# A change to a kernel

A Trainium2 kernel in raw Bass. Each change is traced through the code before it is run; then its result is given, and at the end why.

## The inputs

From the reference program:

~~~python
D_MODEL = 1024
BATCH = 1
SEQ = 2048
DEPTH = 1
SSM_HEADS = 16
SSM_HEAD_DIM = 64
SSM_INNER = SSM_HEADS * SSM_HEAD_DIM
SSM_GROUPS = 4
SSM_HEADS_PER_GROUP = SSM_HEADS // SSM_GROUPS
SSM_STATE = 128
SSM_CONV = 4
SSM_CHUNK = 128
SSM_CONV_DIM = SSM_INNER + 2 * SSM_GROUPS * SSM_STATE
ATTN_HEAD_DIM = 64
ATTN_SLOTS = 8
ATTN_PATTERNS = ((128, 1), (512, 4), (2048, 16))
ATTN_GROUPS = len(ATTN_PATTERNS)
ATTN_Q_WIDTH = ATTN_GROUPS * ATTN_SLOTS * ATTN_HEAD_DIM
ATTN_KV_WIDTH = ATTN_SLOTS * ATTN_HEAD_DIM
ATTN_BLOCK = 128
SC_WIDTH = 512
SC_CONV = 3
N_BRANCH = 3
NORM_EPS = 1e-6
SPLITS = (
    SSM_INNER,
    SSM_CONV_DIM,
    SSM_HEADS,
    ATTN_Q_WIDTH,
    ATTN_KV_WIDTH,
    ATTN_KV_WIDTH,
    ATTN_KV_WIDTH,
    SC_WIDTH,
    SC_WIDTH,
    SC_WIDTH,
    SC_WIDTH,
    N_BRANCH * D_MODEL,
)
IN_WIDTH = sum(SPLITS)
SPLIT_OFFSETS = tuple(int(o) for o in np.cumsum(SPLITS)[:-1])
kernel_name = "hybrid_ssd_dilated_attn_shortconv"
def setup_inputs(seed: int = 0) -> dict:
    key = jax.random.key(seed)
    ks = jax.random.split(key, 16)
    def nrm(k, shape, scale):
        return jax.random.normal(k, shape, jnp.float32) * scale
    x = nrm(ks[0], (BATCH, SEQ, D_MODEL), 1.0)
    norm_pre = 1.0 + nrm(ks[1], (DEPTH, D_MODEL), 0.05)
    norm_post = 1.0 + nrm(ks[2], (DEPTH, D_MODEL), 0.05)
    w_in = nrm(ks[3], (DEPTH, D_MODEL, IN_WIDTH), D_MODEL ** -0.5)
    ssm_conv_w = nrm(ks[4], (DEPTH, SSM_CONV, SSM_CONV_DIM), SSM_CONV ** -0.5)
    ssm_conv_b = nrm(ks[5], (DEPTH, SSM_CONV_DIM), 0.01)
    dt0 = jnp.exp(jax.random.uniform(ks[6], (DEPTH, SSM_HEADS), jnp.float32,
                                     math.log(1e-3), math.log(1e-1)))
    dt_bias = dt0 + jnp.log(-jnp.expm1(-dt0))
    a_log = jnp.log(jax.random.uniform(ks[7], (DEPTH, SSM_HEADS), jnp.float32, 1.0, 16.0))
    d_skip = 1.0 + nrm(ks[8], (DEPTH, SSM_HEADS), 0.05)
    ssm_norm = 1.0 + nrm(ks[9], (DEPTH, SSM_INNER), 0.05)
    sc_conv_w = nrm(ks[10], (DEPTH, SC_CONV, SC_WIDTH), SC_CONV ** -0.5)
    p_ssm = nrm(ks[11], (DEPTH, SSM_INNER, D_MODEL), SSM_INNER ** -0.5)
    p_attn = nrm(ks[12], (DEPTH, ATTN_KV_WIDTH, D_MODEL), ATTN_KV_WIDTH ** -0.5)
    p_sc = nrm(ks[13], (DEPTH, SC_WIDTH, D_MODEL), SC_WIDTH ** -0.5)
    w_out = nrm(ks[14], (DEPTH, D_MODEL, D_MODEL), D_MODEL ** -0.5)
    return {"x": x, "norm_pre": norm_pre, "norm_post": norm_post, "w_in": w_in,
            "ssm_conv_w": ssm_conv_w, "ssm_conv_b": ssm_conv_b, "dt_bias": dt_bias,
            "a_log": a_log, "d_skip": d_skip, "ssm_norm": ssm_norm, "sc_conv_w": sc_conv_w,
            "p_ssm": p_ssm, "p_attn": p_attn, "p_sc": p_sc, "w_out": w_out}
def setup_inputs(seed=0):
    import zlib
    import numpy as np
    out = dict(_drawn_inputs(seed))
    spreads = {}
    factors = {'ssm_conv_b': 6.037, 'd_skip': 9.164}
    for name, (base, spread) in spreads.items():
        noise = np.random.default_rng([zlib.crc32(name.encode()), seed]).standard_normal(out[name].shape)
        drawn = base * np.exp(spread * noise) if base else spread * noise
        out[name] = __import__('jax').numpy.asarray(drawn.astype(out[name].dtype))
    for name, factor in factors.items():
        out[name] = (out[name] * factor).astype(out[name].dtype)
    return out
~~~

## The kernel

This version passes the check below. Parts that the changes do not touch are left out, as marked.

~~~python
from contextlib import ExitStack
import concourse.bass as bass
from concourse import mybir
F32 = mybir.dt.float32
F32R = mybir.dt.float32r
ALU = mybir.AluOpType
ACT = mybir.ActivationFunctionType
P = 128
SEQ, DM = 2048, 1024
KC = DM // P
TILES = SEQ // P
BANK = 512
# ... lines 13 to 15 left out
HALF = SEQ // 2
# ... lines 17 to 20 left out
SC = 512
# ... lines 22 to 28 left out
C_U = C_G + KV
C_B, C_C, C_GSC = C_U + SC, C_U + 2 * SC, C_U + 3 * SC
C_MERGE = C_U + 4 * SC
IN_W = C_MERGE + 3 * DM
class Scope:
    def __init__(self, nc, stack):
        self.nc, self.stack = nc, stack
        self.cleared = []
    def sb(self, name, shape, dt=F32):
        return self.stack.enter_context(self.nc.sbuf_tensor(name, shape, dt))
# ... lines 39 to 42 left out
    def cleared_sem(self, name):
        self.cleared.append(self.nc.alloc_semaphore(name=name))
        return self.cleared[-1]
    def clear(self):
        self.nc.clear_and_free_semaphores(self.cleared)
        self.nc.all_engine_barrier()
    def sems(self, name, n):
        return [self.sem(f"{name}{i}") for i in range(n)]
# ... lines 51 to 53 left out
def projection_stage(nc, w, d, h, wt, v, ident, eps):
    pairs = {"z": SSM // P // 2, "xbc": (C_DT - C_XBC) // P // 2, "q0": KV // P // 2, "q1": KV // P // 2,
             "q2": KV // P // 2, "kv": 2 * KV // P // 2, "g": KV // P // 2,
             "sc": 4 * SC // P // 2, "gates": 3 * DM // P // 2}
    base, n_pairs = {}, 0
    for kind, n in pairs.items():
        base[kind] = n_pairs
        n_pairs += n
# ... lines 62 to 70 stand in the diff
        bias_b, alog_b = s.sb("p_bias", [P, HEADS]), s.sb("p_alog", [P, HEADS])
        w_pre = s.sb("n_wpre", [P, DM])
        ssum, std, rstd = (s.sb(n, [P, 4]) for n in ("n_ssum", "n_std", "n_rstd"))
        acc = s.ps("p_acc", [P, 2, SEQ])
        x_sb = stage[:].rearrange("p a (b n) -> p (a b) n", n=DM)
        x_scaled, h_tok = (work[:, k].rearrange("p (b n) -> p b n", n=DM) for k in range(2))
        tr = acc[:, 1].rearrange("p (b n) -> p b n", n=DM)
        squared = raw[:, 1].rearrange("p c n -> p (c n)")
        dt_raw = work[:HEADS, 0]
        t0, t1, t2, t3 = (work[:, 1, j * TILES * HEADS:(j + 1) * TILES * HEADS] for j in range(4))
        ps_dt, ps_cs, ps_last = (acc[:, 1, at:at + TILES * HEADS] for at in (2 * BANK, 3 * BANK, 3 * BANK + TILES * HEADS))
        x_loaded, pre_loaded = cleared_sems("n_x_loaded", 4), cleared("n_pre_loaded")
# ... lines 83 to 88 left out
        raw_loaded = cleared_sems("p_raw_loaded", 2)
# ... lines 90 to 92 left out
        carried = cleared("p_carried")
        w_made = cleared_sems("p_w_made", 2)
# ... lines 95 to 97 left out
        conv_step = cleared("p_conv_step")
        q_hi_made = cleared("p_q_hi_r")
        hi_stored, lo_stored = cleared_sems("p_hi_stored", 2), cleared_sems("p_lo_stored", 2)
        conv_taken = cleared("p_conv_taken")
# ... lines 102 to 107 stand in the diff
            return h[half][:, bass.ds(n - TILES // 2 * half, 1), part].rearrange("p o c t -> p (o c) t")
        with nc.Block() as block:
            @block.sync
            def _(sp):
                def load(slot, use, col):
                    sp.wait_ge(w_made[slot], use + 1)
                    sp.dma_start(raw[:, slot], w["w_in"][0, :, bass.ds(col, P)].rearrange("(c p) n -> p c n", p=P)
                                 ).then_inc(raw_loaded[slot], 16)
# ... lines 116 to 123 left out
                with sp.Fori(0, TILES // 4 - 1) as i:
                    for k in range(4):
                        n = 4 * i + 4 + k
                        sp.wait_ge(scaled, n + 1)
                        sp.dma_start(x_sb[:, k], w["x"][0, bass.ds(n * P, P), :]).then_inc(x_loaded[k], 16)
# ... lines 129 to 148 left out
                with sp.Fori(0, SC // P) as f:
                    load(1, base["sc"] + 2 * f, C_U + P * f)
                    load(0, base["sc"] + 2 * f + 1, C_C + P * f)
                    load(1, base["sc"] + 2 * f + 1, C_B + P * f)
                    load(0, base["sc"] + 2 * f + 2, C_GSC + P * f)
                gates_done = pairs["gates"] // 3
                run("gates", C_MERGE, 0, gates_done)
                sp.wait_ge(sc_done, SC // P + 1)
                sp.dma_start(dt_raw, d["dt"][0:HEADS, :]).then_inc(dt_loaded, 16)
                for to, of in ((bias_b, "dt_bias"), (alog_b, "a_log"), (v["dskip"], "d_skip")):
# ... lines 159 to 164 stand in the diff
                    pool.sem_inc(w_made[k], 1)
                pool.sem_inc(h_made, 2)
                pool.memset(eps[:], EPS).then_inc(eps_ready, 1)
# ... lines 168 to 175 left out
                def split(slot, use, n):
                    pool.wait_ge(raw_loaded[slot], 16 * use + 16)
                    wait_alone(pool, acc_made[slot], use + 1, carried)
                    pool.tensor_copy(w_hi[:, slot], raw[:, slot]).then_inc(hi_ready, 1)
                    pool.wait_ge(hi_ready, n + 1)
                    pool.tensor_tensor(w_lo[:, slot], raw[:, slot], w_hi[:, slot], ALU.subtract
                                       ).then_inc(w_made[slot], 1)
# ... lines 183 to 192 left out
                pool.wait_ge(raw_loaded[1], 16 * n_pairs + 16)
                pool.tensor_copy(w_hi[:, 2], raw[:, 1]).then_inc(first_made, 1)
# ... lines 195 to 197 left out
            def _(pe):
# ... lines 199 to 208 left out
                def span_of(slot, t, chunks=range(KC)):
                    to = tiled(acc[:, slot, t * BANK:(t + 1) * BANK])
# ... lines 211 to 254 left out
            def _(act):
# ... lines 256 to 318 left out
                for g, (_, r) in enumerate(PATTERNS):
                    with act.Fori(0, pairs["q0"]) as i:
                        for k in range(2):
                            slot, use, n = 1 - k, base[f"q{g}"] + i + k, 2 * g + i
                            to = d["qs"][bass.ds(4 * g + 2 * i + k, 1)]
# ... lines 324 to 380 left out
            def _(dve):
# ... lines 382 to 442 left out
                with dve.Fori(0, SC // P) as f:
# ... lines 444 to 459 left out
                    dve.tensor_tensor(stage[:, 1], stage[:, 1], work[:, 0], ALU.mult).then_inc(sc_done, 1)
                tt, ts, stt = dve.tensor_tensor, dve.tensor_scalar, dve.scalar_tensor_tensor
# ... lines 462 to 464 left out
                tt(chunked(t0), chunked(ps_dt), every(bias_b[:]), ALU.add).then_inc(turn, 1)
# ... lines 466 to 475 left out
                tt(t2, t2, v["dt"][:], ALU.add).then_inc(turn, 1)
                dve.wait_ge(turn, 12)
                dve.reciprocal(t2, t2)
                tt(t3, t3, t1, ALU.mult).then_inc(turn, 1)
                dve.wait_ge(turn, 13)
                tt(t3, t3, t2, ALU.mult).then_inc(turn, 1)
# ... lines 482 to 488 left out
                tt(t0, ps_last, v["cs"][:], ALU.subtract).then_inc(turn, 1)
                dve.wait_ge(turn2, 2)
                tt(v["wdec"][:], v["dt"][:], t1, ALU.mult).then_inc(turn, 1)
        s.clear()
def ssd_gates_stage(nc, w, d, h, wt, v, ident, eps):
    PAIRS, UNITS, ITEMS = TILES // 2, 3 * DM // P, 6
    raw, w_hi, w_lo = wt["raw"], wt["w_hi"], wt["w_lo"]
# ... lines 496 to 502 stand in the diff
        norm_b = s.sb("s_norm", [P, SSM])
        b_tok = s.sb("s_btok", [P, GROUPS * STATE])
# ... lines 505 to 517 left out
        acc = s.ps("s_acc", [P, BANK])
        loaded, z_loaded, norm_loaded = s.sems("s_loaded", 2), s.sems("s_z_loaded", 2), s.sem("s_norm_loaded")
# ... lines 520 to 527 left out
        raw_loaded, w_hi_made, g_stored = s.sem("s_raw_loaded"), s.sem("s_whi_r"), s.sems("s_g_stored", 2)
# ... lines 529 to 538 left out
        w_made = s.sem("s_w_made")
# ... lines 540 to 542 left out
            return ap.rearrange("p (h q) -> p h q", q=HDIM)
        def spread(ap, n, width=HDIM):
            return ap.unsqueeze(2).to_broadcast([P, n, width])
# ... lines 546 to 554 stand in the diff
                    sp.dma_start(raw[:, 0], w["w_in"][0, :, bass.ds(C_MERGE + P * u, P)].rearrange(
                        "(c p) n -> p c n", p=P)).then_inc(raw_loaded, 16)
                def store_item(i, j):
                    sp.wait_ge(item_taken, ITEMS * i + j + 2)
                    sp.dma_start(d["gates"][bass.ds(3 * i + j // 2, 1), :, HALF + j % 2 * BANK:HALF + (j % 2 + 1) * BANK
                                            ].rearrange("o p t -> p (o t)"), g_out[:, j % 2]
                                 ).then_inc(g_stored[j % 2], 16)
                def chunks(i, last):
                    for k in range(2):
                        c = 2 * i + k
                        if not (last and k):
                            sp.wait_ge(y_made, 4 * c + 8)
                            load_chunk(c + 1, 1 - k)
                            load_unit(3 * i + 2 + k)
                        store_item(i, 3 * k)
                        store_item(i, 3 * k + 1)
                        if k and not last:
                            load_unit(3 * i + 4)
                        store_item(i, 3 * k + 2)
# ... lines 574 to 580 stand in the diff
                    chunks(i, False)
                chunks(PAIRS - 1, True)
                sp.wait_ge(stored, 16 * TILES + 16)
                for j in range(2):
                    sp.wait_ge(g_stored[j], 16 * UNITS + 16)
            @block.gpsimd
            def _(pool):
                def take_cs(c, k):
                    wait_alone(pool, y_made, 4 * c + 4, carried)
                    pool.tensor_copy(cs_now[:, k], cs[:, bass.ds(c * HEADS, HEADS)]).then_inc(cs_ready, 1)
                def split(u, slot):
                    pool.wait_ge(raw_loaded, 16 * u)
                    wait_alone(pool, item_made, 2 * u, carried)
                    pool.tensor_copy(w_hi[:, slot], raw[:, 0]).then_inc(w_hi_made, 1)
                    pool.wait_ge(w_hi_made, u)
                    pool.tensor_tensor(w_lo[:, slot], raw[:, 0], w_hi[:, slot], ALU.subtract).then_inc(w_made, 1)
                def chunks(i, last):
                    for k in range(2):
                        c = 2 * i + k
                        at = bass.ds(c * HEADS, HEADS)
# ... lines 601 to 614 left out
                        if k == 0:
                            split(3 * i + 2, 1)
                        elif not last:
                            split(3 * i + 3, 2)
                            split(3 * i + 4, 0)
                pool.sem_inc(xd_made, 1)
                pool.sem_inc(w_made, 1)
                pool.memset(xdt[:, SSM:], 0.0)
                pool.memset(state[:], 0.0).then_inc(state_made, 1)
                pool.tensor_copy(cs_now[:, 0], cs[:, :HEADS]).then_inc(cs_ready, 1)
                split(1, 0)
                with pool.Fori(0, PAIRS - 1) as i:
                    chunks(i, False)
                chunks(PAIRS - 1, True)
            @block.tensor
            def _(pe):
                pe.sem_inc(y_made, 8)
# ... lines 632 to 634 left out
                acc_tiled = acc[:].rearrange("p (n t) -> p n t", t=P)
                with pe.Fori(0, PAIRS) as i:
                    for k in range(2):
                        c = 2 * i + k
                        b_t, c_t = xbc_t[:, k, 8:12], xbc_t[:, k, 12:16]
                        def gates(half):
                            j, part = 3 * k + half // 2, half % 2
                            slot, first = (j // 2 + 2) % 3, 4 * (j % 2)
                            if part == 0:
                                if j % 2 == 0:
                                    pe.wait_ge(w_made, 3 * i + j // 2 + 1)
# ... lines 646 to 713 left out
                        for b in range(KC):
# ... lines 715 to 717 left out
            def _(act):
                act.sem_inc(decay_made, 2)
                act.sem_inc(fall_made, 2)
# ... lines 721 to 726 stand in the diff
                    for k in range(2):
                        c = 2 * i + k
                        def take_item(j):
                            act.wait_ge(item_made, ITEMS * i + j + 5)
                            act.wait_ge(g_stored[j % 2], 48 * i + 16 * (j // 2) + 16)
                            act.activation(g_out[:, j % 2], acc[:], ACT.Copy).then_inc(item_taken, 1)
# ... lines 733 to 743 left out
                        act.activation(x_tok[:], ps_x[:], ACT.Copy).then_inc(x_tok_ready, 1)
                        act.wait_ge(b_transposed, c + 1)
                        act.wait_ge(update_made, c + 1)
                        act.activation(b_tok[:], ps_m[:, :BANK], ACT.Copy).then_inc(b_tok_ready, 1)
# ... lines 748 to 763 left out
                        act.activation(y_out[:], ps_m[:].rearrange("p (b t) -> p b t", t=P), ACT.Copy
                                       ).then_inc(out_taken, 1)
            @block.vector
            def _(dve):
                dve.sem_inc(mix_made, 2)
                dve.sem_inc(y_taken, 2)
                dve.sem_inc(gated, 1)
                dve.wait_ge(norm_loaded, 16)
                tt, stt = dve.tensor_tensor, dve.scalar_tensor_tensor
                with dve.Fori(0, PAIRS) as i:
                    for k in range(2):
                        c = 2 * i + k
                        dve.wait_ge(cb_ready, c + 1)
                        tt(cbm[:], ps_m[:, BANK:].rearrange("p (g l) -> p g l", l=P),
# ... lines 778 to 784 left out
                        def take(g):
# ... lines 786 to 790 left out
                            tt(y[:, at], ps_y[:, g % 2, 0], y[:, at], ALU.add).then_inc(y_taken, 1)
# ... lines 792 to 801 left out
                        tt(y[:], y[:], xd[:], ALU.add).then_inc(skip_added, 1)
                        dve.wait_ge(skip_added, c + 1)
                        dve.wait_ge(z_transposed, c + 1)
                        tt(yg[:], ps_x[:], y[:], ALU.mult).then_inc(gated, 1)
                        dve.wait_ge(sdec_ready, c + 1)
                        dve.wait_ge(update_made, c + 2)
                        tt(state[:], ps_m[:], sdec[:], ALU.add).then_inc(state_made, 1)
# ... lines 809 to 818 left out
    for p, at, n in (("p_ssm", 0, 8), ("p_sc", 8, 4)):
        sp.dma_start(raw[:, at:at + n], w[p][0, :, :P].rearrange("(c p) n -> p c n", p=P)).then_inc(loaded, 16)
def attention_stage(nc, w, d, ident, raw, y_lo):
    NB, PAIRS = TILES, SLOTS // 2
    dil = [x[1] for x in PATTERNS]
    blocks = [[(r, n) for r in range(x) for n in range(SEQ // x // P)] for x in dil]
    steps = [(g, sl, b) for sl in range(2) for g in range(3) for b in range(0, NB, 2)]
    NS, NV = len(steps), 12
    SPAN = NB // 2
    HALF = (NS + NV) // 2
    stores = [1, dil[1], 1]
    with ExitStack() as stack:
# ... lines 831 to 891 left out
        with nc.Block() as block:
            @block.sync
            def _(sp):
# ... lines 895 to 904 left out
                def store(i, g):
                    sp.wait_ge(o_taken, 24 * i + 12 + 4 * g + 6)
                    to = d["att"][g, :, bass.ds(i, 1)]
# ... lines 908 to 954 left out
            def _(pe):
# ... lines 956 to 958 left out
                with pe.Fori(0, PAIRS) as i:
# ... lines 960 to 967 left out
                    def score(j):
# ... lines 969 to 974 left out
                        for e in range(2):
                            at = (b + e) * P
                            to, keys = (e * 2 * P, at - P) if at else (P, 0)
# ... lines 978 to 990 left out
                    def output(j):
# ... lines 992 to 997 left out
                        for e in range(2):
                            first = 2 - width(g, b + e) // P
# ... lines 1000 to 1011 left out
            def _(act):
                act.sem_inc(exped, 4)
                act.sem_inc(t_taken[1], 2)
                copy = lambda to, of: act.activation(to, of, ACT.Copy)
# ... lines 1016 to 1074 left out
BRANCHES = [("y_ssm", "p_ssm", 0, 8), ("y_sc", "p_sc", 8, 4), ("y_attn", "p_attn", 12, 4)]
def merge_branches_stage(nc, w, d, ident, raw, y_lo_of_ssd):
    NM, UNITS, LATE, FULL, SECOND = DM // P, 20, 4, 8, 12
    with ExitStack() as stack:
        s = Scope(nc, stack)
        y_hi, y_lo_of_rest = s.sb("b_yhi", [P, 16, HALF], F32R), s.sb("b_ylo", [P, 8, HALF], F32R)
        w_hi, w_lo = s.sb("b_whi", [P, 2, 16, P], F32R), s.sb("b_wlo", [P, 2, 16, P], F32R)
# ... lines 1082 to 1089 left out
        acc = s.ps("b_acc", [P, 3, HALF])
        ps = s.ps("b_ps", [P, KV // P, 2 * P])
        y_lo = y_lo_of_ssd + [y_lo_of_rest[:, c] for c in range(8)]
# ... lines 1093 to 1096 left out
        y_loaded = s.sems("b_y_loaded", 4)
        gate_loaded, gate_made, acc_made = (s.sems("b_" + n, 3) for n in ("gate_loaded", "gate_r", "acc_r"))
        partial_loaded, raw_loaded, w_hi_made, w_made = (
            s.sems("b_partial_loaded", 2), s.sem("b_raw_loaded"), s.sem("b_whi_r"), s.sem("b_w_r"))
        y_hi_made, y0_made, y1_made, carried = (s.sem("b_" + n) for n in ("yhi_r", "y0_r", "y1_r", "carried"))
        turned = s.sem("b_turned")
        gated = s.sem("b_gated")
        ya_made = s.sem("b_ya_r")
        y_stored = s.sem("b_y_stored")
        summed = s.sem("b_summed")
        acc_taken = s.sems("b_acc_taken", 3)
        stored = s.sems("b_stored", 2)
        o1_half, o1_made = s.sem("b_o1half_r"), s.sem("b_o1_r")
        def halves(t, g):
            return att[:, t, g, :, :PAIR].rearrange("p a (s q) -> p a s q", q=HDIM)
        def share(t, g):
# ... lines 1113 to 1118 stand in the diff
            return 32 * u if u < LATE else 48 + 16 * u if u < FULL else 48 * u - 176
        with nc.Block() as block:
# ... lines 1121 to 1131 stand in the diff
                    sp.dma_start(gate[:, lane], d["gates"][bass.ds(NM * block_of + m, 1), :, half * HALF:(half + 1) * HALF
                                                           ].rearrange("o p t -> p (o t)")).then_inc(gate_loaded[lane], 16)
                def total_of(m, half):
                    return d["merged"][bass.ds(m, 1), :, half * HALF:(half + 1) * HALF].rearrange("o p t -> p (o t)")
# ... lines 1136 to 1142 left out
                for u in range(SECOND):
# ... lines 1144 to 1149 left out
                    for lane, br in lanes(u, k):
                        sp.wait_ge(summed, max(1, u + 1 if u <= LATE + 1 else u if u < FULL else
                                               max(9, 2 * u - (7 if lane == 2 else 8))))
                        load_gate(lane, br, m, 0)
                    if merging:
                        if u < LATE:
                            sp.wait_ge(ya_made, pair + 1)
                        else:
                            sp.wait_ge(ya_made, LATE + 1)
                            sp.wait_ge(y_stored, 16 * (u - FULL) + 16)
                        sp.dma_start(g_t[:], d["g"][:, :, pair * 2 * P:(pair + 1) * 2 * P].rearrange("b p t -> p b t")
                                     ).then_inc(g_loaded, 16)
# ... lines 1162 to 1169 stand in the diff
                                     ).then_inc(y_stored, 16)
                    if u < LATE:
                        load_att(u + 1)
                    elif FULL <= u < SECOND - 1:
                        load_att(pair + 1)
                    sp.wait_ge(summed, u + 2 if u < FULL else 2 * u - 5)
                    sp.dma_start(total_of(m, 0), total[:, k]).then_inc(stored[k], 16)
                def second_half(i, last):
                    for k in range(2):
                        u = SECOND + 2 * i + k
                        for lane, br in lanes(SECOND, k):
                            sp.wait_ge(summed, 2 * u - (7 if lane == 2 else 8))
# ... lines 1182 to 1191 left out
            @block.gpsimd
            def _(pool):
                pool.sem_inc(ya_made, 1)
# ... lines 1195 to 1201 stand in the diff
                    tt(halves(0, 2), halves(0, 2), share(0, 2), ALU.mult).then_inc(part2_made, 1)
                    pool.wait_ge(part_made, 2 * pair + 1)
                    tt(window(0), window(0), window(1), ALU.add).then_inc(o_half, 1)
                    pool.wait_ge(o_half, pair + 1)
                    pool.wait_ge(part2_made, pair + 1)
                    tt(window(0), window(0), window(2), ALU.add).then_inc(o_made, 1)
                split(0, 0, chunks_of(0))
                for u in range(SECOND):
# ... lines 1210 to 1212 left out
                    if u < LATE:
                        at = slice(u * 2 * P, (u + 1) * 2 * P)
                        pool.wait_ge(ya_hi_made, u + 1)
                        tt(y_lo_of_rest[:, 4:, at], g_t[:], y_hi[:, 12:, at].bitcast(F32), ALU.subtract).then_inc(ya_made, 1)
# ... lines 1217 to 1221 left out
            def _(act):
# ... lines 1223 to 1225 left out
                copy = lambda to, of: act.activation(to, of, ACT.Copy)
                def load_y(br, half):
                    y, _, first, n = BRANCHES[br]
                    for c in range(n):
                        act.dma_start(y_raw[first + c], d[y][c, :, half * HALF:(half + 1) * HALF]
                                      ).then_inc(y_loaded[(first + c) // 4], 16)
                def hi_of_y(br, half, part=None):
                    _, _, first, n = BRANCHES[br]
                    for c in range(first, first + n) if part is None else range(4 * part, 4 * part + 4):
                        if br or half:
                            act.wait_ge(y_loaded[c // 4], 64 * (half + 1) if br == 1 else 64)
                        copy(y_hi[:, c], y_raw[c]).then_inc(y_hi_made, 1)
                def split(u, k, at, raw_at):
                    if raw_at is not None:
                        act.wait_ge(raw_loaded, raw_at)
                    v = u - 2
                    if not isinstance(u, int) or v >= FULL:
                        act.wait_ge(acc_made[2], v - FULL + 1)
                    elif v >= LATE:
# ... lines 1245 to 1251 stand in the diff
                def gates(u, use):
                    for lane, _ in use:
                        n = use_of(lane, u)
                        act.wait_ge(gate_loaded[lane], 16 * n + 16)
                        act.activation(gate[:, lane], gate[:, lane], ACT.Sigmoid).then_inc(gate_made[lane], 1)
                load_y(1, 0)
                split(0, 0, chunks_of(0), None)
# ... lines 1259 to 1268 left out
                act.wait_ge(acc_made[0], SECOND - 2)
                load_y(0, 1)
                act.wait_ge(acc_made[1], SECOND - 2)
                load_y(1, 1)
                hi_of_y(0, 1)
                act.wait_ge(acc_made[2], SECOND - FULL)
                act.wait_ge(y_stored, 16 * 4 + 16)
                load_y(2, 1)
                hi_of_y(1, 1)
                hi_of_y(2, 1)
                with act.Fori(0, NM // 2 - 1) as i:
                    for k in range(2):
                        u = SECOND + 2 * i + k
                        split(u + 1, 1 - k, chunks_of(SECOND), 48 * u - 128)
                        gates(u, lanes(SECOND, k))
                split(UNITS - 1, 1, chunks_of(SECOND), raw_count(UNITS - 1))
                for u in range(UNITS - 2, UNITS):
                    gates(u, lanes(SECOND, 0))
            @block.tensor
            def _(pe):
                pe.sem_inc(turned, 1)
                def products(u, k, first):
                    pe.wait_ge(w_made, u + 1)
# ... lines 1292 to 1308 stand in the diff
                            pe.wait_ge(o_made, pair + 1)
                            pe.wait_ge(o1_made, pair + 1)
# ... lines 1311 to 1315 left out
                for first, end in ((0, LATE), (LATE, FULL), (FULL, SECOND), (SECOND, UNITS)):
# ... lines 1317 to 1320 left out
            def _(dve):
                dve.sem_inc(gated, 1)
                dve.sem_inc(summed, 1)
                for lane in range(3):
                    dve.sem_inc(acc_taken[lane], 1)
                tt = dve.tensor_tensor
                def weigh(pair):
# ... lines 1328 to 1331 left out
                    tt(slots(top[:]), of(0, 0), of(1, 0), ALU.max).then_inc(step, 1)
                    dve.wait_ge(step, 5 * pair + 1)
                    tt(slots(top[:]), slots(top[:]), of(2, 0), ALU.max).then_inc(step, 1)
# ... lines 1335 to 1360 left out
                def gate_attention(pair):
                    dve.wait_ge(turned, pair + 2)
                    dve.wait_ge(g_loaded, 16 * (pair + 1))
                    tt(g_t[:], ps[:], g_t[:], ALU.mult).then_inc(gated, 1)
                    if pair < 4:
                        dve.wait_ge(gated, pair + 2)
                        dve.tensor_copy(y_hi[:, 12:, pair * 2 * P:(pair + 1) * 2 * P], g_t[:]).then_inc(ya_hi_made, 1)
                def gate_lane(lane, n):
                    dve.wait_ge(acc_made[lane], n + 1)
                    dve.wait_ge(gate_made[lane], n + 1)
                    tt(gate[:, lane], acc[:, lane], gate[:, lane], ALU.mult).then_inc(acc_taken[lane], 1)
                def add_first(n, k, use):
# ... lines 1373 to 1375 left out
                    tt(total[:, k], gate[:, 0], gate[:, 1], ALU.add).then_inc(summed, 1)
                def add_attention(k, lane, n):
                    dve.wait_ge(acc_taken[lane], n + 2)
                    tt(total[:, k], total[:, k], gate[:, lane], ALU.add).then_inc(summed, 1)
                def lo_of_y(chunks, base, made):
                    for c in chunks:
                        dve.wait_ge(y_hi_made, base + c + 1)
                        tt(y_lo[c], y_raw[c], y_hi[:, c].bitcast(F32), ALU.subtract).then_inc(made, 1)
                for u in range(SECOND):
# ... lines 1385 to 1390 left out
                    if u == 0:
                        lo_of_y(range(4, 12), 0, y0_made)
                    if not merging:
                        n = use_of(k, u)
                        gate_lane(k, n)
                        dve.wait_ge(partial_loaded[k], 16 * ((u - LATE) // 2 + 1))
                        add_attention(k, k, n)
                        continue
                    gate_lane(0, use_of(0, u))
# ... lines 1400 to 1410 stand in the diff
                        for lane in range(2):
                            gate_lane(lane, use_of(lane, u))
                        add_first(use_of(1, u), k, SECOND // 2 + i)
# ... lines 1414 to 1416 left out
def use_of(lane, u, first=None):
    first = first if first is not None else u if isinstance(u, int) else 12
    return u if first < 4 else 4 + (u - 4) // 2 if first < 8 else u - 8 if lane == 2 else u - 2
def output_stage(nc, w, d, out, eps):
    with ExitStack() as stack:
        s = Scope(nc, stack)
        w_hi, w_lo = s.sb("o_whi", [P, KC, DM], F32R), s.sb("o_wlo", [P, KC, DM], F32R)
# ... lines 1424 to 1431 left out
        acc = s.ps("o_acc", [P, 2, DM])
        w_loaded, post_loaded = s.sems("o_w_loaded", KC), s.sem("o_post_loaded")
        m_loaded, x_loaded = s.sems("o_m_loaded", 2), s.sems("o_x_loaded", 2)
        w_hi_made, w_made = s.sem("o_whi_r"), s.sem("o_w_made")
# ... lines 1436 to 1441 left out
        stored = s.sems("o_stored", 2)
        with nc.Block() as block:
# ... lines 1444 to 1497 left out
            def _(pe):
                pe.sem_inc(acc_made, 2)
                def product(c, k):
                    pe.wait_ge(m_made, c + 3)
                    pe.wait_ge(acc_taken, c + 1)
                    for b in range(KC):
                        pe.wait_ge(w_made, b + 1)
                        for t in range(2):
                            span = slice(t * BANK, (t + 1) * BANK)
                            to = acc[:, k, span]
# ... lines 1508 to 1515 left out
            def _(dve):
# ... lines 1517 to 1533 left out
                for c in range(KC):
                    dve.wait_ge(w_hi_made, c + 1)
                    dve.tensor_tensor(w_lo[:, c], w_raw[:, c], w_hi[:, c].bitcast(F32), ALU.subtract).then_inc(w_made, 1)
# ... lines 1537 to 1544 left out
def build(nc, w, out, stages=("proj", "ssd", "attn", "merge", "out"), given=()):
# ... lines 1546 to 1548 left out
    d = {"dt": scratch("s_dt", [P, SEQ]), "z": scratch("s_z", [SSM // P, P, SEQ]),
# ... lines 1550 to 1552 left out
         "gates": scratch("s_gates", [24, P, SEQ]), "y_ssm": scratch("s_yssm", [8, P, SEQ]),
         "att": scratch("s_att", [3, SEQ, SLOTS // 2, 2 * (HDIM + 2)]),
         "y_attn": scratch("s_yattn", [4, P, SEQ]), "merged": scratch("s_merged", [8, P, SEQ])}
    with ExitStack() as stack:
        s = Scope(nc, stack)
        ident = s.sb("ident", [P, P])
        eps = s.sb("eps", [P, 1])
        with ExitStack() as inner:
# ... lines 1561 to 1567 stand in the diff
            with nc.sbuf_tensor("h0", [P, TILES // 2, 2, KC, P], F32R) as h0:
                projection_stage(nc, w, d, (h0, h1), wt, v, ident, eps)
            ssd_gates_stage(nc, w, d, h1, wt, v, ident, eps)
        with ExitStack() as inner:
            k = Scope(nc, inner)
            raw = k.sb("b_raw", [P, 16, P])
            y_lo = k.sb("b_ylo_ssd", [P, 8, HALF], F32R)
            y_lo = [y_lo[:, c] for c in range(8)]
# ... lines 1576 to 1593 left out
~~~

## The check

Each version is built for the chip and then run in the instruction-level simulator with its race detector on. The run must end, and the outputs must be finite and agree with the reference within bounds. A version can fail by a data race, a semaphore race, a deadlock, NaN or inf, wrong values, a read of memory that it has not written, or a refusal by the build. The simulator fills memory that was never written with NaN and refuses most reads of bytes that still belong to an earlier tile.

## Change 1, to the kernel above

~~~diff
--- before.py
+++ after.py
@@ -62,9 +62,8 @@
     with ExitStack() as stack:
         s = Scope(nc, stack)
         cleared, cleared_sems = s.cleared_sem, lambda name, n: [s.cleared_sem(f"{name}{i}") for i in range(n)]
-        raw, w_hi, w_lo = wt["raw"], wt["w_hi"], wt["w_lo"]
+        raw, w_hi, w_lo, work = wt["raw"], wt["w_hi"], wt["w_lo"], wt["work"]
         stage = s.sb("p_stage", [P, 2, SEQ])
-        work = s.sb("p_work", [P, 2, SEQ])
         cw = s.sb("p_cw", [P, 16, 4])
         cb = s.sb("p_cb", [P, 16])
         scw = s.sb("p_scw", [P, 4, 3])
@@ -102,6 +101,7 @@
         sc_step = cleared("p_sc_step")
         sc_done = cleared("p_sc_done")
         dt_loaded, turn, turn2, first_made = (cleared("p_" + n) for n in ("dt_loaded", "turn", "turn2", "first_made"))
+        chunk_loaded = cleared("p_chunk_loaded")
         def tiled(ap):
             return ap.rearrange("p (n t) -> p n t", t=P)
         def tile_of(n, part, half):
@@ -159,6 +159,10 @@
                     sp.dma_start(to[:], w[of][0:1, :].to_broadcast([P, HEADS])).then_inc(dt_loaded, 16)
                 run("gates", C_MERGE, gates_done)
                 load(1, n_pairs, C_MERGE)
+                sp.wait_ge(turn, 3)
+                sp.dma_start(work[:, 0].rearrange("p (b t) -> p b t", t=P), d["xbc"][:, :, :P].rearrange("b p t -> p b t")
+                             ).then_inc(chunk_loaded, 16)
+                sp.wait_ge(chunk_loaded, 16)
             @block.gpsimd
             def _(pool):
                 for k in range(2):
@@ -496,7 +500,7 @@
     dt, cs, ecs, elast, wdec, tri, dskip = (v[n] for n in ("dt", "cs", "ecs", "elast", "wdec", "tri", "dskip"))
     with ExitStack() as stack:
         s = Scope(nc, stack)
-        xbc_t = s.sb("s_xbct", [P, 2, 16, P])
+        xbc_t = wt["work"][:].rearrange("p k (b t) -> p k b t", t=P)
         z_t = s.sb("s_zt", [P, 2, KC, P])
         x_tok, xdec, xd, sdec, state, yg, y, sq, yn = (
             s.sb("s_" + n, [P, SSM]) for n in ("xtok", "xdec", "xd", "sdec", "state", "yg", "y", "sq", "yn"))
@@ -546,9 +550,10 @@
         with nc.Block() as block:
             @block.sync
             def _(sp):
-                def load_chunk(c, k):
+                def load_chunk(c, k, first=False):
                     at = bass.ds(c * P, P)
-                    sp.dma_start(xbc_t[:, k], d["xbc"][:, :, at].rearrange("b p t -> p b t")).then_inc(loaded[k], 16)
+                    if not first:
+                        sp.dma_start(xbc_t[:, k], d["xbc"][:, :, at].rearrange("b p t -> p b t")).then_inc(loaded[k], 16)
                     sp.dma_start(z_t[:, k], d["z"][:, :, at].rearrange("b p t -> p b t")).then_inc(z_loaded[k], 16)
                 def load_unit(u):
                     sp.wait_ge(w_made, u)
@@ -574,7 +579,7 @@
                         sp.wait_ge(out_taken, c + 2)
                         sp.dma_start(d["y_ssm"][:, :, bass.ds(c * P, P)].rearrange("b p t -> p b t"), y_out[:]
                                      ).then_inc(stored, 16)
-                load_chunk(0, 0)
+                load_chunk(0, 0, first=True)
                 load_unit(1)
                 sp.dma_start(norm_b[:], w["ssm_norm"][0:1, :].to_broadcast([P, SSM])).then_inc(norm_loaded, 16)
                 with sp.Fori(0, PAIRS - 1) as i:
@@ -721,6 +726,7 @@
                 act.sem_inc(out_taken, 1)
                 act.sem_inc(stored, 16)
                 act.sem_inc(item_taken, 1)
+                act.sem_inc(loaded[0], 16)
                 for j in range(2):
                     act.sem_inc(g_stored[j], 16)
                 with act.Fori(0, PAIRS) as i:
@@ -1113,6 +1119,9 @@
             return ex[:, t, g].rearrange("p (a s) -> p a s", s=2).unsqueeze(3).to_broadcast([P, SLOTS // 2, 2, HDIM])
         def chunks_of(u):
             return slice(0, 12) if u < LATE else slice(12, 16) if u < FULL else slice(0, 16)
+        def raw_of(u, at):
+            turn = 4 * (u - LATE + 1) % 16 if LATE <= u < FULL else 0
+            return raw[:, turn - 4:turn] if turn else raw[:, at]
         def lanes(u, k):
             return [(0, 0), (1, 1)] if u < LATE else [(k, 2)] if u < FULL else [(0, 0), (1, 1), (2, 2)]
         def raw_count(u):
@@ -1121,11 +1130,11 @@
             @block.sync
             def _(sp):
                 def load_weights(first, u):
-                    sp.wait_ge(w_made, u)
+                    sp.wait_ge(w_made, LATE if first == LATE else u)
                     m = u - (0 if first == 0 else LATE if first < SECOND else SECOND)
                     for _, p, at, n in BRANCHES:
                         if chunks_of(first).start <= at < chunks_of(first).stop:
-                            sp.dma_start(raw[:, at:at + n], w[p][0, :, bass.ds(m * P, P)].rearrange(
+                            sp.dma_start(raw_of(u if first == LATE else 0, slice(at, at + n)), w[p][0, :, bass.ds(m * P, P)].rearrange(
                                 "(c p) n -> p c n", p=P)).then_inc(raw_loaded, 16)
                 def load_gate(lane, br, m, half):
                     block_of = (0, 2, 1)[br]
@@ -1162,8 +1171,8 @@
                     else:
                         sp.wait_ge(stored[k], 16 * (u // 2) + 16)
                         sp.dma_start(total[:, k], total_of(m, 0)).then_inc(partial_loaded[k], 16)
-                    first = next(x for x in (SECOND, FULL, LATE, 0) if u + 2 >= x)
-                    load_weights(first, u + 2)
+                    for v in {LATE - 2: (LATE, *range(LATE + 1, FULL)), LATE - 1: (), LATE: (), LATE + 1: ()}.get(u, (u + 2,)):
+                        load_weights(next(x for x in (SECOND, FULL, LATE, 0) if v >= x), v)
                     if u >= FULL:
                         sp.wait_ge(gated, pair + 2)
                         sp.dma_start(d["y_attn"][:, :, pair * 2 * P:(pair + 1) * 2 * P].rearrange("b p t -> p b t"), g_t[:]
@@ -1195,7 +1204,8 @@
                 tt = pool.tensor_tensor
                 def split(u, k, at):
                     pool.wait_ge(w_hi_made, u + 1)
-                    tt(w_lo[:, k, at], raw[:, at], w_hi[:, k, at].bitcast(F32), ALU.subtract).then_inc(w_made, 1)
+                    tt(w_lo[:, k, at], raw_of(u if at.start else 0, at), w_hi[:, k, at].bitcast(F32), ALU.subtract
+                       ).then_inc(w_made, 1)
                 def weigh(pair):
                     window = lambda g: att[:, 0, g, :, :PAIR]
                     pool.wait_ge(ex_scaled, pair + 1)
@@ -1245,7 +1255,7 @@
                         act.wait_ge(acc_made[v % 2], v // 2 + 3)
                     elif v >= 0:
                         act.wait_ge(acc_made[1], v + 1)
-                    copy(w_hi[:, k, at], raw[:, at]).then_inc(w_hi_made, 1)
+                    copy(w_hi[:, k, at], raw_of(u if at.start else 0, at)).then_inc(w_hi_made, 1)
                 def weights_of_windows(pair):
                     act.wait_ge(low_made, pair + 1)
                     act.activation(ex[:], low[:], ACT.Exp, scale=HDIM ** -0.5).then_inc(ex_made, 1)
@@ -1292,17 +1302,17 @@
                     for lane, br in lanes(first, k):
                         _, _, at, n = BRANCHES[br]
                         pe.wait_ge(acc_taken[lane], use_of(lane, u, first) + 1)
-                        for t in range(2):
+                        steps = [(c, t) for c in range(at, at + n) for t in range(2)]
+                        for c, t in sorted(steps, key=lambda x: x[1]) if first == LATE else steps:
+                            if first == LATE and c == at:
+                                pe.wait_ge(ya_made, 2 * t + 3)
+                            if first in (0, SECOND) and t == 0:
+                                pe.wait_ge(y1_made if first else y0_made, c + 1)
                             span = slice(t * BANK, (t + 1) * BANK)
-                            if first == LATE:
-                                pe.wait_ge(ya_made, 2 * t + 3)
-                            for c in range(at, at + n):
-                                if t == 0 and first in (0, SECOND):
-                                    pe.wait_ge(y1_made if first else y0_made, c + 1)
-                                to = acc[:, lane, span]
-                                pe.matmul(to, w_hi[:, k, c], y_hi[:, c, span], start=c == at, stop=False)
-                                pe.matmul(to, w_hi[:, k, c], y_lo[c][:, span], start=False, stop=False)
-                                last = pe.matmul(to, w_lo[:, k, c], y_hi[:, c, span], start=False, stop=c == at + n - 1)
+                            to = acc[:, lane, span]
+                            pe.matmul(to, w_hi[:, k, c], y_hi[:, c, span], start=c == at, stop=False)
+                            pe.matmul(to, w_hi[:, k, c], y_lo[c][:, span], start=False, stop=False)
+                            last = pe.matmul(to, w_lo[:, k, c], y_hi[:, c, span], start=False, stop=c == at + n - 1)
                         last.then_inc(acc_made[lane], 1)
                         if first in (0, FULL) and lane == 1:
                             pair = u if first == 0 else u - LATE
@@ -1400,11 +1410,13 @@
                     gate_attention(pair)
                     gate_lane(1, use_of(1, u))
                     add_first(use_of(1, u), k, u // 2)
+                    if u == SECOND - 1:
+                        lo_of_y(range(2), 12, y1_made)
                     if u >= FULL:
                         gate_lane(2, use_of(2, u))
                         dve.wait_ge(summed, 2 * u - 6)
                         add_attention(k, 2, use_of(2, u))
-                lo_of_y(range(16), 12, y1_made)
+                lo_of_y(range(2, 16), 12, y1_made)
                 with dve.Fori(0, NM // 2) as i:
                     for k in range(2):
                         u = SECOND + 2 * i + k
@@ -1561,7 +1573,7 @@
             k = Scope(nc, inner)
             h1 = k.sb("h1", [P, TILES // 2, 2, KC, P], F32R)
             wt = {"raw": k.sb("raw", [P, 2, KC, P]), "w_hi": k.sb("w_hi", [P, 3, KC, P], F32R),
-                  "w_lo": k.sb("w_lo", [P, 3, KC, P], F32R)}
+                  "w_lo": k.sb("w_lo", [P, 3, KC, P], F32R), "work": k.sb("work", [P, 2, SEQ])}
             v = {n: k.sb("v_" + n, [P, TILES * HEADS]) for n in ("dt", "a", "cs", "ecs", "elast", "wdec")}
             v.update({"tri": k.sb("v_tri", [P, P]),
                       "ones": k.sb("v_ones", [P, P]), "dskip": k.sb("v_dskip", [P, HEADS])})
~~~

### Trace

1. Hunks in order.
   - Projection: `work` now comes from `wt["work"]`; `p_work` goes.
   - New cleared semaphore `chunk_loaded`.
   - SP tail: wait `turn` 3, DMA of `d["xbc"][:, :, :P]` into `work[:, 0]`, wait 16.
   - SSD: `xbc_t` becomes a view of `work`.
   - `load_chunk(0, 0, first=True)` skips the xbc DMA, and ACT adds 16 to `loaded[0]`.
   - Merge: `raw_of` places units 4 to 7 in four parts of `raw`. `load_weights`, the SP issue schedule and both `split`s follow it.
   - PE `products`: loop order over `(c, t)`.
   - DVE: `lo_of_y(range(2))` moves into unit 11.
   - `build`: allocates `work`.

2. Space. `work` is 2*2048*4 = 16 KiB per partition. In projection it replaces `p_work`, of the same size. In SSD it replaces `s_xbct`, 2*16*128*4 = 16 KiB. Neither stage grows.

3. Early chunk load. The view `"p (b t) -> p b t"` gives 16 blocks of 128, matching 16 blocks of `d["xbc"]`. Does it overwrite `dt_raw`, which is `work[:HEADS, 0]`? SP loads `dt_raw` after `sc_done`, so the convolution product that reads `work[:, 0]` is finished. `t0` is formed from `ps_dt` with an increment of `turn`, and t0 to t3 lie in `work[:, 1]`. The exact number of that increment and the store waits for `d["xbc"]` are in left-out lines. The printed lines show no conflict: the product guarded by `sc_done` and the dt chain both precede the DMA.

4. Ending of that DMA. SP waits `chunk_loaded` 16 before its block ends, and `s.clear()` follows with `all_engine_barrier()`. The bytes are complete before the SSD stage reads them, and no increment is pending at the clear.

5. SSD `loaded[0]`. Can the 16 from ACT be confused with the next DMA's 16? Slot 0 is next loaded for c=2, issued when c=1, after `y_made` 12. PE starts that semaphore at 8 and gains 4 per chunk, so 12 means chunk 0 was computed, after its own use of slot 0. Slot 1 is loaded at c=0 with `y_made` 8, and its old contents (t0 to t3) ended before the barrier. Closed.

6. `raw_of` by number. u=4: `turn`=4, `raw[:, 0:4]`. u=5: 8, `raw[:, 4:8]`. u=6: 12, `raw[:, 8:12]`. u=7: 16%16=0, so `raw[:, at]` with at=12:16. The readers use `u if at.start else 0`. `at.start` is 12 only for units 4 to 7, and symbolic units have start 0, so writer and readers name the same bytes. Shapes are four chunks on both sides.

7. WAR on `raw`. Loads 4 to 7 wait `w_made` 4, which is split 3 done, so the 12 chunks of unit 3 are read. Parts 4 to 7 are disjoint. Load 8 waits `w_made` 8, so all four parts have been read by Pool, whose split waits for ACT's copy. At u=2 the wait for 4 is the one that load 4 had before; split 3 needs load 3, issued at u=1. No cycle. The dictionary gives u=2: 4,5,6,7; u=3,4,5: none; u=6: 8. No unit is lost.

8. Now the completion side of these loads. All four DMAs end in `.then_inc(raw_loaded, 16)`. Before the change load u waited `w_made >= u`, so unit u-1's load had been awaited by ACT before load u was issued. Now `sp.wait_ge(w_made, LATE if first == LATE else u)` lets SP issue 4, 5, 6 and 7 back to back, with nothing between them.
   - `raw_count`: unit 3 is 96, unit 4 is 48+64=112, unit 5 is 128, unit 6 is 144, unit 7 is 160.
   - ACT's `split` does `act.wait_ge(raw_loaded, raw_at)`. The call for these units is in a left-out line, but the printed tail call passes `raw_count(UNITS - 1)`, and the branches of `raw_count` cover 4 to 7.
   
   Question: does 112 mean that unit 4's DMA has landed? Each DMA spreads its 16 increments over up to 16 engines. From 96, sixteen increments can be 12 of load 4 and 4 of load 5. The Trainium skill's DMA page says that two DMAs in flight sharing one semaphore let the wait pass before the first has fully landed, and that completion is not FIFO per issuing engine. So 112 can be met by increments of any of the four DMAs. The same holds for 128 and 144; only 160 is unambiguous.

9. Does some other wait save it? The copy of unit 4 also waits `acc_made[1]`, which PE raises in unit 2 and which says nothing about loads 4 to 7. `w_hi_made` comes after the copy. The other DMAs in this kernel that overlap have a semaphore each (`y_loaded` 4, `stored` 2, `o_w_loaded` KC), or are awaited as a whole total, such as the two loads of a unit below 4 (32 together). Here intermediate totals are awaited with later DMAs in flight. The suspicion stands.

10. PE loop. For units outside LATE the order is c outer, t inner, so two groups are open, in `acc[:, lane, 0:512]` and `acc[:, lane, 512:1024]`. Each is 2 KiB, a separate bank, and the PSUM page of the skill limits `first_mm` clearing to the bank it writes. `start=c == at` and `stop` fall once per bank. `last` is at t=1 and the last c, and matmuls complete in program order. The y waits at t=0 cover t=1. For LATE the stable sort restores t outer, and `ya_made` 2t+3 is waited at c=at. Closed.

11. `lo_of_y(range(2), 12, y1_made)` in u=11. It overwrites `y_lo[0]` and `y_lo[1]`, which lane 0 of unit 11 reads. `gate_lane(0, ...)` in the same unit already waited `acc_made[0]` for that unit. It waits `y_hi_made` 13 and 14, the first copies of `hi_of_y(0, 1)`. ACT reaches these after `acc_made[0]` and `acc_made[1]` of 10, both from PE's unit 11, and before its wait on `acc_made[2]`. Lane 2's gate load needs `summed` 15, reached after unit 10 (1+4+4+2+2+2). No cycle shows, and `y1_made` still counts 0 to 15 in order.

12. Weighing. The space, the shared `work`, the `loaded[0]` substitute, the PE order and the early `lo_of_y` close, apart from left-out lines. The four loads on `raw_loaded` do not: the first wait, for 112, can be met by increments of different DMAs, and ACT could then copy part of `raw` still in flight. The ambiguity exists on every schedule, since SP issues 4, 5, 6 and 7 back to back, with nothing between them. The expected first report is a semaphore race on `raw_loaded`; a data race on `raw` would be its consequence.

Verdict before the run: it fails with a semaphore race (chance of passing: 20 in 100).

### Result

The version failed with a semaphore race.

~~~text
SemaphoreRace: Activation (I-6847) waits for semaphore $193 b_raw_loaded >= 112, which can be met by SP (I-6412) (incremented it to 112) and also by SP (I-6418) (incremented it to 160): on hardware the wait may pass after either.
~~~

## Trying a fix

Steps 8 and 9 found this: Activation's wait `b_raw_loaded >= 112` is `raw_count(4)`; SP's loads 4 to 7, all issued at unit 2, bring 112, 128, 144 and 160. Each late copy must await all four, a total of 160.

~~~diff
--- before.py
+++ after.py
@@ -1248,5 +1248,5 @@
                 def split(u, k, at, raw_at):
                     if raw_at is not None:
-                        act.wait_ge(raw_loaded, raw_at)
+                        act.wait_ge(raw_loaded, raw_count(FULL - 1) if at.start else raw_at)
                     v = u - 2
                     if not isinstance(u, int) or v >= FULL:
~~~

`at.start` is nonzero only for units 4 to 7, so their waits become 160, reachable only by all four loads. These need just `w_made` 4, so no cycle arises. Load 8 waits `w_made` 8, after every wait for 160; later totals stay. The remaining risk is a fault hidden behind the first: SP now runs further ahead in units 3 to 5, past left-out lines, and the early `lo_of_y` is untested. Chance of passing: 82 in 100.

The patched version passed the check.

The pass confirms the cause, and that the early chunk load, the product order and the early `lo_of_y` hold together; it was not run on a chip. "Each late copy must await all four" is too strong: a semaphore per load would also do. The patch removes the ambiguity but orders more than needed: the copy of unit 4 gives up its overlap with loads 5 to 7, which still issue early. The printed lines show no other place to mend.

## Why change 1 failed

The rule comes from the message and the Trainium skill's DMA page: DMAs in flight that share a semaphore can fill one another's count, and completion is not FIFO per issuing engine. In the kernel before the change, load u waited for `w_made` u, so the split of unit u-1 had already awaited its own load. A chip is exposed too: Activation could copy a part of `raw` that has not landed.

The trace in hindsight. The verdict was right, and by the real cause. Step 8 decided it, and step 9 found no other wait ordering the loads; the patched version uses step 8's remark that the full total is unambiguous. Two details do not hold, and neither decides. Step 3 says that the dt chain precedes the DMA: the wait placed before the DMA covers that chain only up to `turn` 3, and the printed chain runs on past 13, but its t0 to t3 lie in `work[:, 1]`, which the DMA does not write. Step 9 counts `y_loaded` among semaphores of one DMA each: `load_y` puts four DMAs on each, and they are awaited as whole totals. Recounted: `summed` reaches 15 after unit 10, and `raw_of` gives four disjoint parts. Step 8 assumed that the left-out call passes `raw_count(4)`; the count in the message agrees with that. Step 3 rested on left-out lines for the third `turn` increment and the stores of `d["xbc"]`. The patched version keeps the early chunk load, the PE order and the early `lo_of_y`, so its pass bears out those closings together, though none was run alone.

To carry over. When a change issues several loads ahead that used to be issued one per consumer step, check every wait on their shared semaphore: with later loads in flight, an intermediate total no longer identifies which load has landed.
